# A change to a kernel

A Trainium2 kernel in raw Bass. Each change is traced through the code before it is run; then its result is given, and at the end why.

## The inputs

From the reference program:

~~~python
D_MODEL = 1024
BATCH = 1
SEQ = 256
DEPTH = 2
MEM_LEN = 256
HEAD_DIM = 64
MIX_WIDTH = 2 * D_MODEL
SSD_WIDTH = MIX_WIDTH // 2
RWKV_WIDTH = MIX_WIDTH - SSD_WIDTH
SSD_HEADS = SSD_WIDTH // HEAD_DIM
SSD_GROUPS = 2
SSD_STATE = 128
SSD_CONV = 4
SSD_CHUNK = 128
SSD_XBC = SSD_WIDTH + 2 * SSD_GROUPS * SSD_STATE
SSD_IN = SSD_WIDTH + SSD_XBC + SSD_HEADS
RWKV_HEADS = RWKV_WIDTH // HEAD_DIM
RWKV_DECAY_LORA = 64
RWKV_ICLR_LORA = 64
RWKV_GATE_LORA = 128
RWKV_IN = 3 * RWKV_WIDTH + RWKV_DECAY_LORA + RWKV_ICLR_LORA + RWKV_GATE_LORA
EVEN_IN = SSD_IN + RWKV_IN
MOBA_HEADS = D_MODEL // HEAD_DIM
MOBA_BLOCK = 256
MOBA_TOPK = 3
MOBA_QBLOCK = 128
XATTN_HEADS = 4
XATTN_HEAD_DIM = D_MODEL // XATTN_HEADS
FFN_RAW = -(-8 * D_MODEL // 3)
FFN_HIDDEN = -(-FFN_RAW // 256) * 256
N_EVEN = (DEPTH + 1) // 2
N_ODD = DEPTH // 2
DEEPNORM_ALPHA = (2 * DEPTH) ** 0.25
DEEPNORM_BETA = (8 * DEPTH) ** -0.25
LN_EPS = 1e-5
RMS_EPS = 1e-5
RWKV_LNX_EPS = 64e-5
GRID_W = 64
def setup_inputs(seed=0):
    out = dict(first_inputs(seed))
    for name, value in second_inputs(seed + 1).items():
        if name != "x":
            out[name + "_2"] = value
    return out
def setup_inputs(seed=0):
    import zlib
    import numpy as np
    out = dict(_drawn_inputs(seed))
    spreads = {}
    factors = {'ada_b_2': 3.432,
     'norm_mix_2': 6.793,
     'norm_ffn_2': 6.605,
     'conv_b1_2': 8.0,
     'conv_dw_b_2': 8.0,
     'conv_norm_2': 8.0}
    for name, (base, spread) in spreads.items():
        noise = np.random.default_rng([zlib.crc32(name.encode()), seed]).standard_normal(out[name].shape)
        drawn = base * np.exp(spread * noise) if base else spread * noise
        out[name] = jnp.asarray(drawn.astype(out[name].dtype))
    for name, factor in factors.items():
        out[name] = (out[name] * factor).astype(out[name].dtype)
    return out
~~~

## The kernel

This version passes the check below. Parts that the changes do not touch are left out, as marked.

~~~python
import itertools
import math
from contextlib import ExitStack
import numpy as np
import concourse.bass as bass
from concourse import mybir
F32 = mybir.dt.float32
F32R = mybir.dt.float32r
ACT = mybir.ActivationFunctionType
ALU = mybir.AluOpType
AX = mybir.AxisListType
P = 128
# ... lines 13 to 15 left out
C = 128
# ... lines 17 to 39 left out
    ("cond", 16), ("ada_b", 96), ("norm_mix", 16), ("norm_ffn", 16), ("conv_b1", 16),
    ("conv_dw", CONV_W * 8), ("conv_dw_b", 8), ("conv_norm", 8), ("heads", 2), ("decay", 8),
]
VOFF, _o = {}, 0
for _n, _c in VECTORS:
    VOFF[_n] = (_o, _c)
# ... lines 46 to 52 stand in the diff
    out = {"ident": s == t, "ones": np.ones((P, P)), "ones_model": np.full((P, P), 1 / D),
           "ones_half": np.full((P, P), 1 / 512), "head_sum": s // HD == t // HD,
           "head_mean": (s // HD == t // HD) / HD, "upper_strict": s < t, "upper": s <= t}
    for k in range(7):
        b = 1 << k
# ... lines 58 to 63 stand in the diff
    q = np.arange(P)[:, None, None] + P * np.arange(2)[None, :, None]
    k = np.arange(T)[None, None, :]
    return np.where(k <= q, 0.0, NEG).astype(np.float32).reshape(P, 2 * T)
def retention_constants():
    m, t = np.arange(T)[:, None], np.arange(T)[None, :]
    fwd = np.concatenate([t + T - m, np.abs(t - m)])
    bwd = np.concatenate([T - t + m, np.abs(t - m)])
    seen_f, seen_b = (m <= t), (m >= t)
    def tiles(a):
        return a.reshape(-1, P, T).transpose(1, 0, 2).reshape(P, -1)
# ... lines 74 to 82 left out
    return dist.astype(np.float32), np.concatenate(order, axis=1).astype(np.float32)
# ... lines 84 to 112 left out
class Marks:
# ... lines 114 to 116 left out
    def sem(self, group):
        if group not in self.sems:
            self.sems[group] = self.ctx.enter_context(self.nc.semaphore(group))
            self.count[group] = 0
        return self.sems[group]
    def up(self, group, label=None, by=1):
        sem = self.sem(group)
        self.count[group] += by
        if label is not None:
            assert label not in self.values, label
            self.values[label] = (group, self.count[group])
        return sem, by
# ... lines 129 to 132 left out
    def prev(self, group):
        return self.sem(group), self.count[group]
    def at(self, label):
        if self.known is None:
            return self.sem("unknown_yet"), 1
        group, n = self.known[label]
        assert n > 0, label
        return self.sem(group), n
def cols(ap, n):
    return ap.rearrange("p (t o) -> p t o", o=1).broadcast_to([ap.shape[0], ap.shape[1], n])
def rows(ap, t):
    return ap.rearrange("p (o n) -> p o n", o=1).broadcast_to([ap.shape[0], t, ap.shape[1]])
def tiles(ap, n):
    return ap.rearrange("p (t n) -> p t n", n=n)
def at(ap, j, width):
    return ap[:, j * width:(j + 1) * width]
class Kernel:
    def __init__(self, nc, ctx, dram, out, marks):
# ... lines 151 to 155 left out
        self.con = self.new("constants", P * len(CONSTS))
# ... lines 157 to 181 left out
    def cc(self, name):
        return self.con[:, COFF[name]:COFF[name] + P]
    def bank(self, i, lo=0, n=512):
        return self.psum[:, i, lo:lo + n]
# ... lines 186 to 210 left out
    def bank(self, j):
        return self.bank0 + j // self.halves % self.depth * self.nb
# ... lines 213 to 232 left out
def act_piece(k, upto):
    act, m = k.act, k.m
    while k.hi_at < min(upto + 1, PARTS * len(k.rounded)):
# ... lines 236 to 241 left out
        act.activation(k.piece_hi[p % PIECES][:, 0:hi - lo], k.ring[s % RING][:, lo:hi], ACT.Copy).then_inc(*m.up("piece_hi"))
# ... lines 243 to 261 left out
        ins = pe.matmul(out, l, r, start=start and q == 0, stop=stop and q == 2)
# ... lines 263 to 285 left out
def pe_tiles(k, L, half):
    pe, n = k.pe, L.n
    for kk in range(4 * half, 4 * half + 4):
        after(k, pe, *L.parts_from(kk))
        for mt in range(2):
            p = (PARTS * L.first + 2 * half + mt) % PIECES
# ... lines 292 to 311 left out
        ins = pe_tiles(k, L, part // 2) if by == 2 else pe_piece(k, L, j, part)
        ins.then_inc(*m.up("piece_used", by=by))
        next(ops, None)
def pe_warm(k, n, bank=7):
# ... lines 316 to 354 left out
class Start:
# ... lines 356 to 368 left out
    def act(self):
        k, m, act = self.k, self.k.m, self.k.act
        act.dma_start(self.wdt[:, :], k.dram["w_dt"]).then_inc(*m.up("load_w_dt", "load.w_dt", 16))
        act.dma_start(k.con[:, :], k.dram["consts"]).then_inc(*m.up("load_consts", "load.consts", 16))
        act.dma_start(self.w2a2[:, :], k.dram["w2a2"]).then_inc(*m.up("load_w2a2", "load.w2a2", 16))
        act.wait_ge(*m.at("load.x"))
        act.activation(self.xs.hi[:, :], k.X[:, :], ACT.Copy).then_inc(*m.up("start_act", "x.hi"))
        act.wait_ge(*m.at("load.vectors"))
        act.activation(self.scond[:, :], k.vv("cond"), ACT.Silu).then_inc(*m.up("start_act", "silu_cond"))
    def dve(self):
# ... lines 379 to 387 left out
        dve.wait_ge(*m.prev("start_dve"))
        dve.wait_ge(*m.at("silu_cond"))
        dve.tensor_copy(tiles(k.cond32[:, :], 32)[:, :, 0:2], tiles(self.scond[:, :], 2)).then_inc(*m.up("start_dve", "cond32"))
class Ssd:
# ... lines 392 to 460 left out
    def act_slot(self, slot):
# ... lines 462 to 476 left out
        for n, a, c, g in self.units:
            if slot == a + 1 and c == 0:
                act.wait_ge(*m.at(f"ssd.cb{n}"))
                act.activation(self.bt[n][:, :], k.bank(2, 160, P), ACT.Copy).then_inc(*m.up("ssd_act", f"ssd.bt{n}"))
# ... lines 481 to 492 left out
            if slot == a + 4 and c == 0:
                act.wait_ge(*m.at(f"ssd.s_p{n}"))
                act.activation(self.S0[:, g * 512:g * 512 + 512], k.bank(2), ACT.Copy).then_inc(*m.up("ssd_act", f"ssd.s{n}"))
                yield
    def dve_slot(self, slot):
        k, m, dve = self.k, self.k.m, self.k.dve
        d16 = self.d16
        def chain():
            dve.wait_ge(*m.prev("ssd_dve"))
        if slot == 0:
            after(k, dve, "ssd.dt_raw", "load.vectors")
            dve.tensor_scalar(d16[0], k.psum[0:16, 2, 0:T], self.heads[:, 0:1], None, ALU.add).then_inc(*m.up("ssd_dve"))
# ... lines 505 to 509 left out
        if slot == 1:
            dve.wait_ge(*k.m.at("ssd.enabs"))
            dve.tensor_scalar(d16[2], d16[1], 1.0, None, ALU.add).then_inc(*m.up("ssd_dve", "ssd.enabs1"))
            yield
        if slot == 2:
            dve.wait_ge(*k.m.at("ssd.ln"))
            dve.tensor_scalar(d16[2], d16[2], -1.0, 1e-30, ALU.add, ALU.max).then_inc(*m.up("ssd_dve"))
# ... lines 517 to 519 left out
        if slot == 3:
# ... lines 521 to 527 left out
            dve.tensor_tensor(d16[0], d16[0], d16[3], ALU.add).then_inc(*m.up("ssd_dve"))
            yield
        if slot == 4:
# ... lines 531 to 535 left out
            for c in range(NC):
                s_ = slice(c * C, c * C + C)
                ins = dve.tensor_tensor_scan(d16[4][:, s_], d16[2][:, s_], d16[1][:, s_], 0.0, ALU.mult, ALU.add)
# ... lines 539 to 561 left out
    def dve_convolve(self, t):
# ... lines 563 to 567 left out
        for w in range(4):
            src, wk = xb3[:, t:t + 1, w:w + T], k.vec[:, oc + w * XBC_T + t:oc + w * XBC_T + t + 1]
            if w == 0:
                dve.tensor_scalar(o, src, wk, k.vec[:, ob + t:ob + t + 1], ALU.mult, ALU.add).then_inc(*m.up("conv_dve"))
            else:
                dve.wait_ge(*m.prev("conv_dve"))
                dve.scalar_tensor_tensor(o, src, wk, o, ALU.mult, ALU.add).then_inc(*m.up("conv_dve", f"ssd.conv{t}" if w == 3 else None))
            if w % 2:
                yield
    def dve_differences(self, n, a, c, g):
# ... lines 578 to 580 left out
        if g == 0:
            dve.wait_ge(*m.prev("ssd_dve"))
            dve.tensor_copy(dT[:, :], k.psum[:, 2, 0:32]).then_inc(*m.up("ssd_dve"))
        dve.tensor_tensor(self.cb[n % 2][:, :], k.bank(2, 32, C), k.cc("upper"), ALU.mult).then_inc(*m.up("ssd_dve", f"ssd.cb{n}"))
        dve.wait_ge(*m.prev("ssd_dve"))
# ... lines 586 to 592 left out
        dve.wait_ge(*m.prev("ssd_dve"))
# ... lines 594 to 615 left out
    def dve_sum(self, n, a, c, g):
        k, m, dve = self.k, self.k.m, self.k.dve
        dve.wait_ge(*m.at(f"ssd.yp{n}"))
        for hh in range(2):
# ... lines 620 to 622 left out
            dve.tensor_tensor(o, o, y, ALU.add).then_inc(*m.up("ssd_dve", f"ssd.y{n}" if hh else None))
            yield
    def pe_tail(self):
# ... lines 626 to 628 left out
        for g in range(2):
            for kk in range(4):
                ins = pe.matmul(k.bank(7, g * T, T), k.cc("ones_half"), at(k.norm_tiles, 4 * g + kk, T), start=kk == 0, stop=kk == 3)
# ... lines 632 to 645 left out
    def dve_tail(self):
# ... lines 647 to 653 left out
        dve.wait_ge(*m.prev("ssd_dve"))
# ... lines 655 to 660 left out
class InProj:
# ... lines 662 to 673 left out
    def act(self):
# ... lines 675 to 677 left out
        for j, (kind, r) in enumerate(IN_ORDER):
# ... lines 679 to 688 left out
            elif kind == "xbc":
                act.activation(tiles(st.XBC[:, :], T + 3)[:, 2 * r:2 * r + 2, 3:T + 3], tiles(res, T), ACT.Copy).then_inc(*m.up("out_act", f"in.out{j}"))
                m.name(f"xbc{r}", "out_act")
            else:
                for t in (2 * r, 2 * r + 1):
                    ins = act.activation(tile_of(st.rs, t), tile_of(res, t % 2), ACT.Copy, scale=self.keep[:, t:t + 1])
                ins.then_inc(*m.up("out_act", f"kept{r}"))
    def act_beside(self, j):
        k, m, act = self.k, self.k.m, self.k.act
        if j == 12:
            lo = self.rwkv.lo
            act.wait_ge(*m.at("in.out10"))
            act.activation(lo[0:64, :], lo[0:64, :], ACT.Tanh).then_inc(*m.up("rwkv_act", "rwkv.tanh"))
# ... lines 702 to 705 left out
    def dve(self):
# ... lines 707 to 711 left out
        dve.tensor_scalar(self.keep[:, :], k.vv("mu"), -1.0, 1.0, ALU.mult, ALU.add).then_inc(*m.up("start_dve", "keep"))
        for j, (kind, r) in enumerate(IN_ORDER):
# ... lines 714 to 719 left out
            if kind == "rw":
                dve.wait_ge(*m.at(f"kept{r}"))
                for t in (2 * r, 2 * r + 1):
                    o = st.rs[:, t * T + 1:t * T + T]
                    ins = dve.scalar_tensor_tensor(o, tile_of(L.result(j), t % 2)[:, 0:T - 1], k.vec[:, omu + t:omu + t + 1], o, ALU.mult, ALU.add)
# ... lines 725 to 730 left out
class Ada:
    def __init__(self, k):
        self.k = k
        self.at = range(len(k.order), len(k.order) + M_ADA.slabs)
# ... lines 735 to 737 left out
        self.sel = k.con[:, COFF["cond_sum"]:COFF["cond_sum"] + 2]
# ... lines 739 to 756 left out
    def act(self):
        k, m, act = self.k, self.k.m, self.k.act
        for u in range(M_ADA.slabs):
            act.wait_ge(*m.at(f"ada.read{u}"))
            act.activation(self.rows[u % 2][:, :], k.bank(6 + u % 2, 0, 256), ACT.Copy).then_inc(*m.up("ada_act", f"ada.row{u}"))
            yield
            yield
    def dve(self):
        k, m, dve = self.k, self.k.m, self.k.dve
        for u in range(M_ADA.slabs):
# ... lines 767 to 769 left out
            dve.tensor_tensor(tiles(at(k.mods, u, 4), 2), tiles(k.bank(6 + u % 2, 256, 4), 2), bias, ALU.add).then_inc(*m.up("ada_dve", f"ada.out{u}"))
# ... lines 771 to 778 left out
    for part in parts:
        yield from part
class Pair:
    def __init__(self, k, p):
        self.p = p
        self.EX, self.DE, self.AR, self.KB = k.new("exp", T), k.new("decay", T), k.new("a_r", 4 * C), k.new("k_b", 2 * T)
        self.VP, self.TR = k.new("v_pair", T), k.new("by_token", 4 * P)
# ... lines 786 to 797 stand in the diff
        self.k, self.st, self.ssd = k, st, ssd
        n8 = DT * T
        k.top = st.behind_rs
        self.ada = Ada(k)
        self.Rr, self.Kr, self.Vr = st.rs[:, 0:n8], st.rs[:, n8:2 * n8], st.rs[:, 2 * n8:3 * n8]
        self.lo, self.gl = st.rs[:, 24 * T:25 * T], st.rs[:, 25 * T:26 * T]
        self.SG, self.CS, self.KK, self.BV = (k.new(n, n8) for n in ("sig_w", "cum", "kk", "b_vec"))
# ... lines 805 to 814 left out
    def pe_lora(self, b):
# ... lines 816 to 821 left out
        ins.then_inc(*m.up("rwkv_pe", f"rwkv.lora{b}"))
    def act_lora(self, b):
# ... lines 824 to 826 left out
        for i in range(4):
            kk = b % 2 * 4 + i
            act.activation(tile_of(dst, kk), k.bank(4 + b % 2 * 2 + i // 2, i % 2 * T, T), ACT.Sigmoid,
                           bias=k.vv(bias, kk, 1)).then_inc(*m.up("rwkv_act", f"rwkv.{label}{kk}"))
            yield
    def dve_scans(self, tt):
        k, m, dve = self.k, self.k.m, self.k.dve
        for t in tt:
            dve.wait_ge(*m.at(f"rwkv.sg{t}"))
            for q in (2 * t, 2 * t + 1):
                ins = dve.tensor_tensor_scan(self.CS[:, q * C:q * C + C], self.on[:, :], self.SG[:, q * C:q * C + C], 0.0, ALU.mult, ALU.add)
            ins.then_inc(*m.up("rwkv_dve"))
            yield
    def pe_prepare(self):
# ... lines 841 to 843 left out
        for kk in range(DT):
            ins = pe.matmul(k.bank(kk // 2, kk % 2 * T, T), k.cc("head_sum"), tile_of(self.SQ, kk), start=True, stop=True)
        ins.then_inc(*m.up("rwkv_pe", "rwkv.kk_norm"))
        pe.wait_ge(*m.at("rwkv.bv7"))
        pe_warm(k, 10, 6)
    def act_prepare(self):
        k, m, act, st = self.k, self.k.m, self.k.act, self.st
        act.wait_ge(*m.at("rwkv.kk_raw"))
        act.activation(self.SQ[:, :], self.KK[:, :], ACT.Square).then_inc(*m.up("rwkv_act", "rwkv.kk_sq"))
        for b in (2, 3):
            in_turn(self.act_lora(b))
        act.activation(self.gl, self.gl, ACT.Sigmoid).then_inc(*m.up("rwkv_act", "rwkv.gl"))
        act.wait_ge(*m.at("rwkv.kk_max"))
        act.activation(self.SQ[:, :], self.SQ[:, :], ACT.Ln).then_inc(*m.up("rwkv_act"))
        act.wait_ge(*m.prev("rwkv_act"))
        act.activation(self.SQ[:, :], self.SQ[:, :], ACT.Exp, scale=-0.5).then_inc(*m.up("rwkv_act", "rwkv.kk_inv"))
        act.wait_ge(*m.at(f"rwkv.prepared{DT - 1}"))
        act.activation(self.fac[:, :], self.edge[:, :].rearrange("p (w t c) -> p w t c", w=2, c=2)[:, 1, :, 0], ACT.Exp,
                       scale=-KAPPA).then_inc(*m.up("rwkv_act", "rwkv.fac"))
    def pool_prepare(self):
        k, m, pool = self.k, self.k.m, self.k.pool
        pool.wait_ge(*m.at(f"rwkv.bv{DT - 1}"))
        pool.tensor_scalar(self.AK[:, :], self.BV[:, :], -1.0, None, ALU.add).then_inc(*m.up("rwkv_pool"))
        pool.wait_ge(*m.prev("rwkv_pool"))
        pool.tensor_tensor(tiles(self.AK[:, :], T), tiles(self.AK[:, :], T), cols(k.vv("k_a"), T), ALU.mult).then_inc(*m.up("rwkv_pool", "rwkv.ak"))
    def dve_prepare(self):
        k, m, dve = self.k, self.k.m, self.k.dve
        def chain():
            dve.wait_ge(*m.prev("rwkv_dve"))
        after(k, dve, "shifted", "ssd.end_in")
        dve.tensor_tensor(tiles(self.KK[:, :], T), tiles(self.Kr, T), cols(k.vv("k_k"), T), ALU.mult).then_inc(*m.up("rwkv_dve", "rwkv.kk_raw"))
# ... lines 875 to 877 left out
        dve.tensor_copy(self.edge[:, 0:16], q3[:, :, C // 2 - 1]).then_inc(*m.up("rwkv_dve"))
        dve.wait_ge(*k.m.at("rwkv.kk_norm"))
        dve.tensor_scalar(self.SQ[:, :], k.banks(0, 4), 1e-24, None, ALU.max).then_inc(*m.up("rwkv_dve", "rwkv.kk_max"))
        for t in range(DT):
# ... lines 882 to 884 left out
            dve.tensor_tensor(two, two, cols(self.edge[:, 2 * t:2 * t + 2], C), ALU.subtract).then_inc(*m.up("rwkv_dve", f"rwkv.cs{t}"))
        chain()
        e3 = self.edge[:, :].rearrange("p (w t c) -> p w t c", w=2, c=2)
        dve.tensor_tensor(e3[:, 1, :, 0], q3.rearrange("p (t c) n -> p t c n", c=2)[:, :, 0, C - 1], e3[:, 0, :, 1], ALU.add).then_inc(*m.up("rwkv_dve"))
        after(k, dve, "rwkv.kk_inv", "rwkv.ak")
        for t in range(DT):
            kk, bv, kr = (tile_of(a, t) for a in (self.KK, self.BV, self.Kr))
            dve.tensor_tensor(kk, kk, tile_of(self.SQ, t), ALU.mult).then_inc(*m.up("rwkv_dve"))
            dve.scalar_tensor_tensor(kr, tile_of(self.AK, t), 1.0, kr, ALU.add, ALU.mult)
            chain()
            dve.tensor_tensor(bv, bv, kk, ALU.mult).then_inc(*m.up("rwkv_dve", f"rwkv.prepared{t}"))
# ... lines 896 to 901 stand in the diff
            after(k, pe, f"rw{q}.aa", f"rw{q}.v")
            if q > 1:
                pe.wait_ge(*m.at(f"rw{q - 2}.bonus"))
            for c in range(NC):
                for e in range(2):
                    p_ = slice(64 * e, 64 * e + 64)
                    ins = pe.matmul(k.bank(w.b + e, c * 256, 256), KB[p_, T + c * C:T + c * C + C], AR[p_, c * 256:c * 256 + 256], start=True, stop=True)
            ins.then_inc(*m.up("rwkv_pe", f"rw{q}.gb_p"))
            yield
            for j, src in enumerate((VP[:, 0:C], VP[:, C:T], KB[:, 0:C], KB[:, T:T + C])):
                ins = pe.transpose(k.bank(w.b + 2, j * P, P), src, k.cc("ident"))
            ins.then_inc(*m.up("rwkv_pe", f"rw{q}.tr_p"))
            pe.wait_ge(*m.at(f"rw{q}.gb"))
            for c in range(NC):
                for e in range(2):
                    p_ = slice(64 * e, 64 * e + 64)
                    ins = pe.matmul(k.bank(w.b + e, c * 256, 256), KB[p_, c * C:c * C + C], AR[p_, c * 256:c * 256 + 256], start=True, stop=True)
            ins.then_inc(*m.up("rwkv_pe", f"rw{q}.gk_p"))
# ... lines 920 to 926 stand in the diff
                ml = w.ML[:, lev % 2 * 4 * C:(lev % 2 + 1) * 4 * C]
                pe.wait_ge(*m.at(f"rw{q}.ml{lev}"))
# ... lines 929 to 941 stand in the diff
                    ins.then_inc(*m.up("rwkv_pe", f"rw{q}.q{lev}"))
                for u in range(4):
                    ins = pe.matmul(k.bank(w.L2, u * C, C), T1[:, u * C:u * C + C], XT[:, u * C:u * C + C], start=True, stop=True)
                ins.then_inc(*m.up("rwkv_pe", f"rw{q}.qt{lev}"))
                yield
            for c in range(NC):
                v_c, by = TR[:, c * P:c * P + P], (w.L1, w.L2)[c]
                if c == 0:
                    pe.wait_ge(*m.at(f"rw{q}.xt6"))
                else:
                    pe.wait_ge(*m.at(f"rw{q}.st"))
                    pe.matmul(k.bank(w.L0, 0, P), AR[:, 256:256 + C], ST, start=True, stop=False)
                for e in range(2):
                    ins = pe.matmul(k.bank(w.L0, e * 64, 64), w.gk4[:, 2 * e + c, 0, :], v_c[:, e * 64:e * 64 + 64], start=c == 0, stop=e == 1 or c == 0)
                ins.then_inc(*m.up("rwkv_pe", f"rw{q}.r0_p{c}"))
# ... lines 957 to 960 left out
                if c == 0:
                    pe.matmul(k.bank(w.L2, 0, P), TR[:, 256:384], v_c, start=True, stop=False)
                yield
                pe.wait_ge(*m.at(f"rw{q}.r0{c}"))
                for e in range(2):
                    ins = pe.matmul(k.bank(w.L0, 128 + e * 64, 64), XT[:, (2 * e + c) * C:(2 * e + c) * C + C], R0[:, e * 64:e * 64 + 64], start=True, stop=True)
                ins.then_inc(*m.up("rwkv_pe", f"rw{q}.sa_p{c}"))
                yield
                pe.wait_ge(*m.at(f"rw{q}.sa{c}"))
                if c == 0:
                    pe.matmul(k.bank(w.L2, 0, P), TR[:, 384:512], SA, start=False, stop=True).then_inc(*m.up("rwkv_pe", f"rw{q}.st_p"))
                for e in range(2):
                    ins = pe.matmul(k.bank(by, e * P, P), SA, w.gb4[:, 2 * e + c, 1, :], start=False, stop=e == 1)
                ins.then_inc(*m.up("rwkv_pe", f"rw{q}.y_p{c}"))
                yield
            pe.wait_ge(*m.at(f"rw{q}.rk"))
            pe.matmul(k.bank(w.L0, 0, T), k.cc("head_sum"), tile_of(self.KK, q), start=True, stop=True).then_inc(*m.up("rwkv_pe", f"rw{q}.bonus_p"))
            yield
    def act_pairs(self, w):
        k, m, act = self.k, self.k.m, self.k.act
        for q in range(w.p, DT, 2):
# ... lines 982 to 987 left out
            act.activation(w.EX[:, :], cs, ACT.Exp, scale=KAPPA).then_inc(*m.up("rwkv_act", f"rw{q}.ex"))
            act.wait_ge(*m.at(f"rw{q}.de_in"))
            act.activation(w.DE[:, :], w.DE[:, :], ACT.Exp, scale=-KAPPA).then_inc(*m.up("rwkv_act", f"rw{q}.de"))
            act.activation(cs, cs, ACT.Exp, scale=-KAPPA).then_inc(*m.up("rwkv_act", f"rw{q}.er"))
            act.activation(w.VP[:, :], tile_of(self.Vr, q), ACT.Copy).then_inc(*m.up("rwkv_act", f"rw{q}.v"))
            yield
            yield
            act.wait_ge(*m.at(f"rw{q}.tr_p"))
# ... lines 996 to 1006 stand in the diff
                act.wait_ge(*m.at(f"rw{q}.r0_p{c}"))
                act.activation(w.R0, k.bank(w.L0, 0, P), ACT.Copy).then_inc(*m.up("rwkv_act", f"rw{q}.r0{c}"))
                yield
                act.wait_ge(*m.at(f"rw{q}.sa_p{c}"))
                act.activation(w.SA, k.bank(w.L0, 128, P), ACT.Copy).then_inc(*m.up("rwkv_act", f"rw{q}.sa{c}"))
                yield
                yield
            yield
    def dve_pairs(self, w):
        k, m, dve = self.k, self.k.m, self.k.dve
        KB, DE, EX = w.KB, w.DE[:, :], w.EX[:, :]
# ... lines 1018 to 1023 stand in the diff
            dve.tensor_tensor(DE, cs, tile_of(self.SG, q), ALU.subtract).then_inc(*m.up("rwkv_dve", f"rw{q}.de_in"))
            dve.wait_ge(*m.at(f"rw{q}.ex"))
            dve.tensor_tensor(KB[:, 0:T], kr, EX, ALU.mult)
            dve.tensor_tensor(KB[:, T:2 * T], bv, EX, ALU.mult)
            dve.wait_ge(*m.at(f"rw{q}.er"))
            dve.tensor_tensor(w.ar4[:, :, 1, :], tiles(rr, C), tiles(cs, C), ALU.mult)
            dve.scalar_tensor_tensor(w.ar4[:, :, 0, :], tiles(kk, C), -1.0, tiles(DE, C), ALU.mult, ALU.mult).then_inc(*m.up("rwkv_dve", f"rw{q}.aa"))
            yield
            dve.wait_ge(*m.at(f"rw{q}.gb_p"))
            dve.tensor_tensor(tiles(w.GB[:, :], 256), two, rows(up2, 4), ALU.mult).then_inc(*m.up("rwkv_dve", f"rw{q}.gb"))
            dve.wait_ge(*m.prev("rwkv_dve"))
            dve.tensor_tensor(t4, w.gb4[:, :, 0, :], rows(k.cc("lev0"), 4), ALU.mult).then_inc(*m.up("rwkv_dve"))
            dve.wait_ge(*m.prev("rwkv_dve"))
            dve.tensor_tensor(t4, t4, rows(k.cc("ident"), 4), ALU.add).then_inc(*m.up("rwkv_dve", f"rw{q}.xt0"))
# ... lines 1038 to 1048 stand in the diff
                dve.wait_ge(*m.at(f"rw{q}.qt{lev}"))
                dve.tensor_tensor(w.XT[:, :], w.XT[:, :], k.bank(w.L2), ALU.add).then_inc(*m.up("rwkv_dve", f"rw{q}.xt{lev}"))
                yield
            for c in range(NC):
                by = (w.L1, w.L2)[c]
                yield
                yield
                if c == 0:
                    after(k, dve, f"rw{q}.st_p", "rwkv.fac")
                    dve.scalar_tensor_tensor(w.ST, k.bank(w.L2, 0, P), self.fac[:, q:q + 1], k.cc("head_sum"), ALU.mult, ALU.mult).then_inc(*m.up("rwkv_dve", f"rw{q}.st"))
                dve.wait_ge(*m.at(f"rw{q}.y_p{c}"))
                for e in range(2):
                    p_, o = slice(64 * e, 64 * e + 64), q * T + c * C
                    ins = dve.tensor_scalar(self.CS[p_, o:o + C], k.psum[p_, by, e * P:e * P + P], 1.0, None, ALU.mult)
                ins.then_inc(*m.up("rwkv_dve", f"rw{q}.y{c}"))
                yield
# ... lines 1065 to 1070 stand in the diff
            yield
            yield
            yield
            for lev in range(1, 7):
                after(k, pool, *([f"rw{q}.gb"] if lev < 3 else [f"rw{q}.p{lev - 2}"]))
                if lev == 1 and q > 1:
                    pool.wait_ge(*m.at(f"rw{q - 2}.p6"))
                pool.tensor_tensor(tiles(w.ML[:, lev % 2 * 4 * C:(lev % 2 + 1) * 4 * C], C), w.gb4[:, :, 0, :], rows(k.cc(f"lev{lev}"), 4),
                                   ALU.mult).then_inc(*m.up("rwkv_pool", f"rw{q}.ml{lev}"))
                if lev > 1:
# ... lines 1081 to 1088 left out
    def pe_loop(self):
        in_turn(self.pe_pairs(self.pairs[0]), self.skewed(self.pe_pairs(self.pairs[1])), in_row(self.ssd.pe_tail(), self.ada.pe()))
        self.k.m.name("rwkv.loop.pe", "rwkv_pe")
    def act_loop(self):
        in_turn(self.act_pairs(self.pairs[0]), self.skewed(self.act_pairs(self.pairs[1])), in_row(self.ssd.act_tail(), self.ada.act()))
        self.k.m.name("rwkv.loop.act", "rwkv_act")
    def dve_loop(self):
        in_turn(self.dve_pairs(self.pairs[0]), self.skewed(self.dve_pairs(self.pairs[1])), in_row(self.ssd.dve_tail(), self.ada.dve()))
        self.k.m.name("rwkv.loop.dve", "rwkv_dve")
# ... lines 1098 to 1101 left out
    def pe_finish(self):
# ... lines 1103 to 1116 left out
        ins.then_inc(*m.up("rwkv_pe", "rwkv.g"))
# ... lines 1118 to 1120 left out
    def heads_of(self, src, h, label):
        k = self.k
        for kk in self.HALVES[h]:
            ins = k.pe.matmul(k.bank(4 + kk // 2, kk % 2 * T, T), k.cc("head_mean"), tile_of(src, kk), start=True, stop=True)
        ins.then_inc(*k.m.up("rwkv_pe", label))
    def act_finish(self):
        k, m, act, st = self.k, self.k.m, self.k.act, self.st
        after(k, act, "ssd.end", "rwkv.loop.pe", "rwkv.loop.dve", "rwkv.loop.pool")
        act.activation(self.msA.hi[:, :], st.mix[:, :], ACT.Copy).then_inc(*m.up("rwkv_act", "rwkv.ms_hi"))
        act_round(k, self.A.first)
        for h in range(2):
            w = slice(h * 4 * T, h * 4 * T + 4 * T)
            act.wait_ge(*m.at(f"rwkv.y_c{h}"))
            act.activation(self.SG[:, w], self.CS[:, w], ACT.Square).then_inc(*m.up("rwkv_act", f"rwkv.y_sq{h}"))
        act_round(k, self.A.first + 1)
        for h in range(2):
            w = slice(h * 4 * T, h * 4 * T + 4 * T)
            act.wait_ge(*m.at(f"rwkv.yv{h}"))
            act.activation(self.BV[:, w], k.banks(4 + 2 * h, 2), ACT.Ln, bias=k.eps[:, 4:5]).then_inc(*m.up("rwkv_act", f"rwkv.y_ln{h}"))
        act.wait_ge(*m.prev("rwkv_act"))
        for h in range(2):
            w = slice(h * 4 * T, h * 4 * T + 4 * T)
            act.activation(self.BV[:, w], self.BV[:, w], ACT.Exp, scale=-0.5).then_inc(*m.up("rwkv_act", f"rwkv.y_r{h}"))
        act_round(k, self.A.first + 2)
        act_round(k, self.A.first + 3)
        for t in range(DT):
# ... lines 1147 to 1149 left out
            act.activation(tile_of(self.msB.hi, t), tile_of(self.CS, t), ACT.Copy).then_inc(*m.up("rwkv_act", f"rwkv.hi{t}"))
    def dve_finish(self):
        k, m, dve, st = self.k, self.k.m, self.k.dve, self.st
        first = self.A.first
        def take(r):
            dve.wait_ge(m.sem("piece_used"), self.A.last_piece(r))
            xs = at(k.X, r, 2 * T)
            dve.scalar_tensor_tensor(xs, xs, ALPHA, self.A.result(r), ALU.mult, ALU.add).then_inc(*m.up("out_dve", f"mixa.out{r}"))
        after(k, dve, "rwkv.loop.pe", "rwkv.loop.act", "rwkv.loop.pool", "rwkv.ms_hi")
        dve.tensor_tensor(self.msA.lo[:, :], st.mix[:, :], self.msA.hi[:, :].bitcast(F32), ALU.subtract).then_inc(*m.up("rwkv_dve", "rwkv.ms_lo"))
        for h in range(2):
            w = slice(h * 4 * T, h * 4 * T + 4 * T)
            dve.wait_ge(*k.m.at(f"rwkv.ym{h}"))
            dve.tensor_tensor(self.CS[:, w], self.CS[:, w], k.banks(4 + 2 * h, 2), ALU.subtract).then_inc(*m.up("rwkv_dve", f"rwkv.y_c{h}"))
        dve_rest(k, first)
        for t in range(DT):
            kk = tile_of(self.KK, t)
            dve.tensor_scalar(kk, kk, k.vv("lnx_b", t, 1), None, ALU.add).then_inc(*m.up("rwkv_dve"))
        dve_rest(k, first + 1)
        take(0)
        for t in range(DT):
            y = tile_of(self.CS, t)
            dve.wait_ge(*k.m.at(f"rwkv.y_r{t // 4}"))
            dve.tensor_tensor(y, y, tile_of(self.BV, t), ALU.mult).then_inc(*m.up("rwkv_dve"))
            dve.wait_ge(*m.prev("rwkv_dve"))
            dve.scalar_tensor_tensor(y, y, k.vv("lnx_g", t, 1), tile_of(self.KK, t), ALU.mult, ALU.add).then_inc(*m.up("rwkv_dve"))
# ... lines 1176 to 1179 left out
        for t in range(DT):
            y = tile_of(self.CS, t)
            dve.tensor_tensor(y, y, k.bank(4 + t // 2, t % 2 * T, T), ALU.mult).then_inc(*m.up("rwkv_dve", f"rwkv.y{t}"))
# ... lines 1183 to 1185 left out
        for t in range(DT):
            dve.wait_ge(*k.m.at(f"rwkv.hi{t}"))
            dve.tensor_tensor(tile_of(self.msB.lo, t), tile_of(self.CS, t), tile_of(self.msB.hi, t).bitcast(F32), ALU.subtract).then_inc(*m.up("rwkv_dve", f"rwkv.lo{t}"))
# ... lines 1189 to 1191 left out
class Residual:
# ... lines 1193 to 1206 left out
    def dve(self, beside=None):
# ... lines 1208 to 1210 left out
        def take(r, res):
# ... lines 1212 to 1214 left out
            dve.scalar_tensor_tensor(xs, xs, self.alpha, res, ALU.mult, ALU.add).then_inc(*m.up("out_dve", f"{L.name}.out{r}"))
# ... lines 1216 to 1218 left out
class Norm:
# ... lines 1220 to 1223 left out
        self.source, self.bank = source, bank
# ... lines 1225 to 1241 left out
    def pe_mean(self, g):
        k, (ts, *written) = self.k, self.groups[g]
        after(k, k.pe, *written)
        for i, t in enumerate(ts):
            ins = k.pe.matmul(k.bank(4, 0, self.n), k.cc("ones_model"), self.src(t), start=g == 0 and i == 0,
                              stop=g == len(self.groups) - 1 and i == len(ts) - 1)
        ins.then_inc(*k.m.up("norm_pe", f"{self.name}.mean{g}"))
    def pe_var(self, u):
# ... lines 1250 to 1252 left out
        for t in ts:
            ins = k.pe.matmul(k.bank(self.bank, lo, self.sq_n), k.cc("ones_model"), self.slot(t, self.sq_n), start=t == 0, stop=t == DT - 1)
# ... lines 1255 to 1327 left out
    def act_high(self, t):
# ... lines 1329 to 1331 left out
        if self.silu:
            act.activation(self.dst(t), self.slot(t, n), ACT.Silu).then_inc(*m.up("norm_act", f"{nm}.y{t}"))
            act.wait_ge(*m.prev("norm_act"))
# ... lines 1335 to 1438 left out
class CrossAttention:
# ... lines 1440 to 1443 left out
        self.S, self.PT, self.st = k.new("probs", 8 * T), k.new("probs_t", 8 * T), k.new("stats", 16)
# ... lines 1445 to 1463 left out
        for qt in range(2):
# ... lines 1465 to 1471 left out
        for qt in range(2):
# ... lines 1473 to 1484 left out
    def act(self):
        k, m, act, nm = self.k, self.k.m, self.k.act, self.nm
        act_round(k, self.XQ.first)
        def take_q(r, res):
            act.activation(at(self.Q, r, 512), res, ACT.Copy).then_inc(*m.up("out_act", f"{nm}.xq.out{r}"))
# ... lines 1490 to 1508 left out
    def act_exp(self, h):
        k, m, act, nm, st = self.k, self.k.m, self.k.act, self.nm, self.st
        act.wait_ge(*m.at(f"{nm}.mx{h}"))
        for qt in range(2):
            i = 2 * h + qt
            act.activation(self.S[:, i * T:(i + 1) * T], k.bank(4 + h, qt * T, T), ACT.Exp, bias=st[:, i:i + 1], scale=256 ** -0.5,
                           accum_out=st[:, 8 + i:9 + i]).then_inc(*m.up("att_act", f"{nm}.e{h}" if qt else None))
            yield
    def act_turn(self, h):
        k, m, act, nm = self.k, self.k.m, self.k.act, self.nm
        act.wait_ge(*m.at(f"{nm}.pt_p{h}"))
        act.activation(at(self.PT, h, 512), k.bank(4 + h), ACT.Copy).then_inc(*m.up("att_act", f"{nm}.pt{h}"))
    def act_high(self, h):
        k, m, act, nm = self.k, self.k.m, self.k.act, self.nm
        act.wait_ge(*m.at(f"{nm}.o_p{h}"))
        act.activation(at(self.O.hi, h, 512), k.bank(4 + h), ACT.Copy).then_inc(*m.up("att_act", f"{nm}.o_hi{h}"))
# ... lines 1525 to 1545 left out
    def dve_max(self, h):
# ... lines 1547 to 1550 left out
        dve.wait_ge(*m.prev("att_dve"))
        dve.tensor_scalar(mx, mx, -256 ** -0.5, None, ALU.mult).then_inc(*m.up("att_dve", f"{nm}.mx{h}"))
    def dve_divide(self, h):
# ... lines 1554 to 1557 left out
        dve.wait_ge(*m.prev("att_dve"))
# ... lines 1559 to 1563 left out
class Ffn:
# ... lines 1565 to 1573 left out
    def act(self):
        k, m, act, n, nm = self.k, self.k.m, self.k.act, self.n, self.nm
        act_round(k, self.L.first)
        def take(r, res):
# ... lines 1578 to 1582 left out
            act.activation(at(self.h.hi, r, n), pr, ACT.Copy).then_inc(*m.up("ffn_act", f"{nm}.hi{r}"))
# ... lines 1584 to 1594 left out
class Moba:
# ... lines 1596 to 1600 left out
        self.S, self.PT = ([k.new(f"{n}{i}", 2 * self.W) for i in range(4)] for n in ("probs", "probs_t"))
# ... lines 1602 to 1607 left out
    def bank(self, i):
        return (4, 6, 0, 2)[i % 4]
# ... lines 1610 to 1642 left out
        for qt in range(2):
# ... lines 1644 to 1665 left out
    def act(self):
# ... lines 1667 to 1669 left out
        def take_q(r, res):
            act.activation(at(self.Q, r, 512), res, ACT.Copy).then_inc(*m.up("out_act", f"mo.q.out{r}"))
        def take_k(r, res):
            act.activation(at(self.K, r, 512), res, ACT.Copy).then_inc(*m.up("out_act", f"mo.k.out{r}"))
# ... lines 1674 to 1676 left out
        for j in range(4):
            act_slot(k, self.LV, j, self.act_beside(j))
            act.wait_ge(m.sem("piece_used"), self.LV.last_piece(j))
            act.activation(tiles(self.Vt[:, :], D)[:, :, j * 256:j * 256 + 256], tiles(self.LV.result(j), 256), ACT.Copy).then_inc(*m.up("out_act", f"mo.v.out{j}"))
# ... lines 1681 to 1692 left out
    def act_exp(self, i):
        k, m, act = self.k, self.k.m, self.k.act
        act.wait_ge(*m.at(f"mo{i}.mx"))
        for qt in range(2):
# ... lines 1697 to 1700 left out
            ins.then_inc(*m.up("att_act", f"mo{i}.e{qt}"))
            yield
    def act_turn(self, i):
        k, m, act = self.k, self.k.m, self.k.act
        act.wait_ge(*m.at(f"mo{i}.pt_p"))
        act.activation(tiles(self.PT[i % 4][:, :], self.W), self.scores(i), ACT.Copy).then_inc(*m.up("att_act", f"mo{i}.pt"))
    def act_high(self, i):
        k, m, act = self.k, self.k.m, self.k.act
        after(k, act, f"mo{i}.o_p", "mo.v.multiplied")
        act.activation(at(self.split.hi, i, T), k.bank(self.bank(i), 0, T), ACT.Copy).then_inc(*m.up("att_act", f"mo{i}.hi"))
# ... lines 1711 to 1732 left out
    def dve_max(self, i):
# ... lines 1734 to 1737 left out
        mask = self.am[:, 0:P].rearrange("p (e b n) -> p e b n", e=1, b=1).broadcast_to([P, 2, 2, P])
        dve.tensor_tensor(diagonal, diagonal, mask, ALU.add).then_inc(*m.up("att_dve"))
        dve.wait_ge(*m.prev("att_dve"))
        for qt in range(2):
            dve.tensor_reduce(self.maxima(i, qt), s[:, :, qt * P:P + 2 * qt * P], AX.X, ALU.max).then_inc(*m.up("att_dve"))
        dve.wait_ge(*m.prev("att_dve"))
        mx = self.st[:, 8 * i:8 * i + 4]
        dve.tensor_scalar(mx, mx, -HD ** -0.5, None, ALU.mult).then_inc(*m.up("att_dve", f"mo{i}.mx"))
    def dve_divide(self, i):
# ... lines 1747 to 1750 left out
        dve.wait_ge(*m.prev("att_dve"))
        s = tiles(self.S[i % 4][:, :], self.W)
        for qt in range(2):
            w = slice(qt * P, P + 2 * qt * P)
            dve.tensor_tensor(s[:, :, w], s[:, :, w], cols(self.sums(i, qt), P + qt * P), ALU.mult).then_inc(*m.up("att_dve", f"mo{i}.pr{qt}"))
# ... lines 1756 to 1759 left out
class Memory:
# ... lines 1761 to 1764 left out
    def slabs(self, layer, i, source):
# ... lines 1766 to 1769 left out
        def take_k(j):
            k.act.activation(at(self.Kall, first + j, 512), L.result(j), ACT.Copy).then_inc(*k.m.up("out_act", f"{L.name}.out{j}"))
        def take_v(j):
            to = tiles(self.Vall[:, :], D)[:, :, (first + j) * 256:(first + j) * 256 + 256]
            k.act.activation(to, tiles(L.result(j), 256), ACT.Copy).then_inc(*k.m.up("out_act", f"{L.name}.out{j}"))
# ... lines 1775 to 1779 left out
    def act(self):
        k, m = self.k, self.k.m
        k.act.wait_ge(*m.at("load.mem"))
        k.act.activation(self.Mx.hi[:, :], self.Kall[:, :], ACT.Copy).then_inc(*m.up("mem_act", "mem.hi"))
# ... lines 1784 to 1794 left out
def dve_gains(k):
    dve, m = k.dve, k.m
    for layer in range(2):
        for i, (gain, part) in enumerate((("norm_mix", 0), ("norm_ffn", 3))):
            g = k.gains[:, 16 * (2 * layer + i):16 * (2 * layer + i) + 16]
            dve.tensor_scalar(g, mod(k, layer, part + 1), 1.0, None, ALU.add).then_inc(*m.up("norm_dve"))
            dve.wait_ge(*m.prev("norm_dve"))
# ... lines 1802 to 1805 left out
class Gated:
# ... lines 1807 to 1814 left out
    def dve(self):
# ... lines 1816 to 1819 left out
        def take(r, res):
            g = k.mods[:, self.layer * 96 + self.part * 16 + r * 2 * mo:self.layer * 96 + self.part * 16 + (r + 1) * 2 * mo]
            if r:
                dve.wait_ge(*m.prev("out_dve"))
            dve.tensor_tensor(tiles(tm, T), tiles(res, T), cols(g, T), ALU.mult).then_inc(*m.up("out_dve", f"{L.name}.out{r}"))
            dve.wait_ge(*m.prev("out_dve"))
            dve.tensor_tensor(at(self.R, r, width), at(self.R, r, width), tm, ALU.add).then_inc(*m.up("out_dve", f"{L.name}.sum{r}"))
        dve_linear(k, L, take)
        m.name(f"{L.name}.done", "out_dve")
class GatedX:
# ... lines 1830 to 1837 left out
    def dve(self):
        k, m, dve, L = self.k, self.k.m, self.k.dve, self.L
        dve_rest(k, L.first)
        def take(r, res):
            o = self.layer * 96 + self.part * 16 + 1 + 2 * r
            dve.scalar_tensor_tensor(at(k.X, r, T), res, k.mods[:, o:o + 1], at(k.X, r, T), ALU.mult, ALU.add).then_inc(*m.up("out_dve", f"{L.name}.out{r}"))
# ... lines 1844 to 1846 left out
class Conv:
# ... lines 1848 to 1891 left out
    def act(self):
# ... lines 1893 to 1902 left out
        for q, part in enumerate(self.of_pe):
            for t in range(CONV_W):
# ... lines 1905 to 1907 left out
                act.activation(self.diag[i % self.DIAG][:, :], k.cc("ident"), ACT.Copy, scale=self.tap(t, part[0])).then_inc(*m.up("conv_act", f"cv.diag{i}"))
# ... lines 1909 to 1923 left out
    def dve_taps(self):
        k, m, dve = self.k, self.k.m, self.k.dve
        for part in self.of_dve:
# ... lines 1927 to 1931 left out
            dve.tensor_scalar(a, self.src(0, part), self.tap(0, c), k.vv("conv_dw_b", c, 1), ALU.mult, ALU.add).then_inc(*m.up("conv_dve"))
            yield
            for t in range(1, CONV_W):
                dve.wait_ge(*m.prev("conv_dve"))
                dve.scalar_tensor_tensor(a, self.src(t, part), self.tap(t, c), a, ALU.mult, ALU.add).then_inc(*m.up("conv_dve"))
                yield
    def dve(self):
# ... lines 1939 to 1947 left out
        for j in range(L.m.slabs):
# ... lines 1949 to 1954 left out
            dve.scalar_tensor_tensor(self.yp3[:, 2 * j:2 * j + 2, PAD:PAD + T], tiles(L.result(j)[:, 0:w2], T), k.vec[:, ob + j:ob + j + 1],
                                     tiles(at(self.sg, j % 4, w2), T), ALU.add, ALU.mult).then_inc(*m.up("out_dve", f"cv.c1.out{j}"))
# ... lines 1957 to 2474 left out
~~~

## The check

Each version is built for the chip and then run in the instruction-level simulator with its race detector on. The run must end, and the outputs must be finite and agree with the reference within bounds. A version can fail by a data race, a semaphore race, a deadlock, NaN or inf, wrong values, a read of memory that it has not written, or a refusal by the build. The simulator fills memory that was never written with NaN and refuses most reads of bytes that still belong to an earlier tile.

## Change 1, to the kernel above

~~~diff
--- before.py
+++ after.py
@@ -46,7 +46,7 @@
     _o += _c
 NVEC = _o
 CONSTS = ["ident", "ones", "ones_model", "ones_half", "head_sum", "head_mean", "upper_strict", "upper",
-          "lev0"] + [f"lev{k}" for k in range(1, 7)] + ["swap", "cond_sum"]
+          "lev0"] + [f"lev{k}" for k in range(1, 7)] + ["swap", "cond_sum", "block", "fold"]
 COFF = {n: i * P for i, n in enumerate(CONSTS)}
 def shape_constants():
     s, t = np.arange(P)[:, None], np.arange(P)[None, :]
@@ -58,6 +58,8 @@
         lev = (s // (2 * b) == t // (2 * b)) & (s % (2 * b) < b) & (t % (2 * b) >= b)
         out[f"lev{k}"] = lev
     out["cond_sum"] = (s % 32 == t) & (t < 2)
+    out["block"] = s // 32 == t // 32
+    out["fold"] = s % 32 == t
     out["swap"] = np.where(s == t + 64, -1.0, 0.0) + np.where(t == s + 64, 1.0, 0.0)
     return np.concatenate([out[n].astype(np.float32) for n in CONSTS], axis=1)
 def attention_masks():
@@ -786,12 +788,14 @@
         self.GB, self.GK, self.ML = k.new("gram_b", 8 * C), k.new("gram_k", 8 * C), k.new("level", 8 * C)
         self.XI, self.XT, self.T1 = k.new("inv", 4 * C), k.new("inv_t", 4 * C), k.new("prod", 4 * C)
         self.R0, self.SA, self.ST = self.EX[:, 0:P], self.EX[:, P:2 * P], self.VP[:, 0:P]
+        self.XIF, self.T1F, self.XTF = self.EX[:, 0:P], self.EX[:, P:2 * P], self.VP[:, P:2 * P]
         self.b = 3 * p
         self.L0, self.L1, self.L2 = self.b, self.b + 1, self.b + 2
         self.ar4 = self.AR[:, :].rearrange("p (c w n) -> p c w n", c=2, w=2)
         self.gb4, self.gk4 = (tiles(g[:, :], C).rearrange("p (q w) n -> p q w n", w=2) for g in (self.GB, self.GK))
 def tile_of(a, t):
     return a[:, t * T:t * T + T]
+FOLD = 32
 class Rwkv:
     SKEW = 11
     def __init__(self, k, st, ssd):
@@ -896,6 +900,7 @@
     def pe_pairs(self, w):
         k, m, pe = self.k, self.k.m, self.k.pe
         AR, KB, VP, TR, XI, XT, T1, R0, SA, ST = w.AR, w.KB, w.VP, w.TR, w.XI, w.XT, w.T1, w.R0, w.SA, w.ST
+        fold = k.con[:, COFF["fold"]:COFF["fold"] + FOLD]
         after(k, pe, "rwkv.kk_max", "rwkv.bv7")
         for q in range(w.p, DT, 2):
             yield
@@ -920,7 +925,7 @@
             yield
             after(k, pe, f"rw{q}.tr", f"rw{q}.xt0")
             for u in range(4):
-                ins = pe.transpose(k.bank(w.b + 2, u * C, C), XT[:, u * C:u * C + C], k.cc("ident"))
+                ins = pe.matmul(k.bank(w.b + 2, u * FOLD, FOLD), XT[:, u * C:u * C + C], fold, start=True, stop=True)
             ins.then_inc(*m.up("rwkv_pe", f"rw{q}.xi_p"))
             yield
             for lev in range(1, 7):
@@ -929,13 +934,29 @@
                 pe.wait_ge(*m.at(f"rw{q}.x{lev - 1}"))
                 if lev == 1:
                     pe.wait_ge(*m.at(f"rw{q}.gk"))
+                if lev < 5:
+                    for u in range(4):
+                        ins = pe.matmul(k.bank(w.L0, u * FOLD, FOLD), ml[:, u * C:u * C + C], w.XIF[:, u * FOLD:u * FOLD + FOLD], start=True, stop=True)
+                    ins.then_inc(*m.up("rwkv_pe", f"rw{q}.p{lev}"))
+                    yield
+                    pe.wait_ge(*m.at(f"rw{q}.t{lev}"))
+                    if lev > 1:
+                        pe.wait_ge(*m.at(f"rw{q}.xt{lev - 1}"))
+                    for u in range(4):
+                        ins = pe.matmul(k.bank(w.L1, u * FOLD, FOLD), XT[:, u * C:u * C + C], w.T1F[:, u * FOLD:u * FOLD + FOLD], start=True, stop=True)
+                    ins.then_inc(*m.up("rwkv_pe", f"rw{q}.q{lev}"))
+                    pe.wait_ge(*m.at(f"rw{q}.spread{lev}"))
+                    for u in range(4):
+                        ins = pe.matmul(k.bank(w.L2, u * FOLD, FOLD), T1[:, u * C:u * C + C], w.XTF[:, u * FOLD:u * FOLD + FOLD], start=True, stop=True)
+                    ins.then_inc(*m.up("rwkv_pe", f"rw{q}.qt{lev}"))
+                    yield
+                    continue
                 for u in range(4):
                     ins = pe.matmul(k.bank(w.L0, u * C, C), ml[:, u * C:u * C + C], XI[:, u * C:u * C + C], start=True, stop=True)
                 ins.then_inc(*m.up("rwkv_pe", f"rw{q}.p{lev}"))
                 yield
                 pe.wait_ge(*m.at(f"rw{q}.t{lev}"))
-                if lev > 1:
-                    pe.wait_ge(*m.at(f"rw{q}.xt{lev - 1}"))
+                pe.wait_ge(*m.at(f"rw{q}.xt{lev - 1}"))
                 if lev < 6:
                     for u in range(4):
                         ins = pe.matmul(k.bank(w.L1, u * C, C), XT[:, u * C:u * C + C], T1[:, u * C:u * C + C], start=True, stop=True)
@@ -996,11 +1017,14 @@
             act.activation(w.TR[:, :], k.bank(w.b + 2), ACT.Copy).then_inc(*m.up("rwkv_act", f"rw{q}.tr"))
             yield
             act.wait_ge(*m.at(f"rw{q}.xi_p"))
-            act.activation(w.XI[:, :], k.bank(w.b + 2), ACT.Copy).then_inc(*m.up("rwkv_act", f"rw{q}.x0"))
+            act.activation(w.XIF, k.bank(w.b + 2, 0, 4 * FOLD), ACT.Copy).then_inc(*m.up("rwkv_act", f"rw{q}.x0"))
             yield
             for lev in range(1, 7):
                 act.wait_ge(*m.at(f"rw{q}.p{lev}"))
-                act.activation(w.T1[:, :], k.bank(w.L0), ACT.Copy).then_inc(*m.up("rwkv_act", f"rw{q}.t{lev}"))
+                if lev < 5:
+                    act.activation(w.T1F, k.bank(w.L0, 0, 4 * FOLD), ACT.Copy).then_inc(*m.up("rwkv_act", f"rw{q}.t{lev}"))
+                else:
+                    act.activation(w.T1[:, :], k.bank(w.L0), ACT.Copy).then_inc(*m.up("rwkv_act", f"rw{q}.t{lev}"))
                 yield
                 yield
             for c in range(NC):
@@ -1018,6 +1042,7 @@
         two = k.psum[:, w.b:w.b + 2, :].rearrange("p b (c n) -> p (b c) n", n=256)
         up2 = k.con[:, COFF["upper_strict"]:COFF["upper_strict"] + 2 * C]
         t4 = tiles(w.XT[:, :], C)
+        half = tiles(w.T1[:, 0:8 * FOLD], 2 * FOLD)
         for q in range(w.p, DT, 2):
             cs, rr, kr, bv, kk = (tile_of(a, q) for a in (self.CS, self.Rr, self.Kr, self.BV, self.KK))
             dve.wait_ge(*m.prev("rwkv_dve"))
@@ -1038,11 +1063,28 @@
             yield
             dve.wait_ge(*m.at(f"rw{q}.gk_p"))
             dve.tensor_tensor(tiles(w.GK[:, :], 256), two, rows(up2, 4), ALU.mult).then_inc(*m.up("rwkv_dve", f"rw{q}.gk"))
+            dve.tensor_tensor(half, t4[:, :, 0:2 * FOLD], t4[:, :, 2 * FOLD:], ALU.add).then_inc(*m.up("rwkv_dve"))
+            dve.wait_ge(*m.prev("rwkv_dve"))
+            dve.tensor_tensor(tiles(w.XTF, FOLD), half[:, :, 0:FOLD], half[:, :, FOLD:], ALU.add).then_inc(*m.up("rwkv_dve"))
             dve.scalar_tensor_tensor(kk, rr, k.vv("r_k", q, 1), kr, ALU.mult, ALU.mult).then_inc(*m.up("rwkv_dve", f"rw{q}.rk"))
             yield
             yield
             for lev in range(1, 7):
-                yield
+                if lev < 5:
+                    dve.wait_ge(*m.at(f"rw{q}.t{lev}"))
+                    self.spread(w.T1, w.T1F).then_inc(*m.up("rwkv_dve", f"rw{q}.spread{lev}"))
+                yield
+                if lev < 5:
+                    dve.wait_ge(*m.at(f"rw{q}.q{lev}"))
+                    dve.tensor_tensor(w.XIF, w.XIF, k.bank(w.L1, 0, 4 * FOLD), ALU.add).then_inc(*m.up("rwkv_dve", f"rw{q}.x{lev}" if lev < 4 else None))
+                    dve.wait_ge(*m.at(f"rw{q}.qt{lev}"))
+                    dve.tensor_tensor(w.XTF, w.XTF, k.bank(w.L2, 0, 4 * FOLD), ALU.add).then_inc(*m.up("rwkv_dve"))
+                    dve.wait_ge(*m.prev("rwkv_dve"))
+                    if lev == 4:
+                        self.spread(w.XI, w.XIF).then_inc(*m.up("rwkv_dve", f"rw{q}.x{lev}"))
+                    self.spread(w.XT, w.XTF).then_inc(*m.up("rwkv_dve", f"rw{q}.xt{lev}"))
+                    yield
+                    continue
                 if lev < 6:
                     dve.wait_ge(*m.at(f"rw{q}.q{lev}"))
                     dve.tensor_tensor(w.XI[:, :], w.XI[:, :], k.bank(w.L1), ALU.add).then_inc(*m.up("rwkv_dve", f"rw{q}.x{lev}"))
@@ -1065,6 +1107,11 @@
             dve.wait_ge(*m.at(f"rw{q}.bonus_p"))
             dve.tensor_tensor(kk, tile_of(self.Vr, q), k.bank(w.L0, 0, T), ALU.mult).then_inc(*m.up("rwkv_dve", f"rw{q}.bonus"))
             yield
+    def spread(self, whole, folded):
+        k, b = self.k, P // FOLD
+        by_block = folded.rearrange("p (u o n) -> p u o n", o=1, n=FOLD).broadcast_to([P, 4, b, FOLD])
+        mask = k.cc("block").rearrange("p (o b n) -> p o b n", o=1, n=FOLD).broadcast_to([P, 4, b, FOLD])
+        return k.dve.tensor_tensor(whole[:, :].rearrange("p (u b n) -> p u b n", b=b, n=FOLD), by_block, mask, ALU.mult)
     def pool_pairs(self, w):
         k, m, pool = self.k, self.k.m, self.k.pool
         for q in range(w.p, DT, 2):
~~~

### Trace

1. The hunks in order.
 - CONSTS gains "block" and "fold", so `k.con` grows by 256 fp32 columns, or 1 KiB per partition.
 - `shape_constants` defines both.
 - Pair gets aliases XIF=EX[:,0:128], T1F=EX[:,128:256] and XTF=VP[:,128:256]. FOLD is 32.
 - `pe_pairs`: xi_p becomes four 32-column matmuls. Levels 1 to 4 use 32-column operands in banks L0, L1 and L2, with a new wait on spread.
 - `act_pairs`: x0 and t1 to t4 copy 128 columns.
 - `dve_pairs`: two folding adds through T1[:,0:256] into XTF, then spreads and folded updates.
 - `spread` is a new method.

2. Is the algebra right? `lev{k}` has blocks of 2b = 2^(k+1) columns, so level 4 has blocks of 32 and level 5 of 64. Up to level 4 every factor is block diagonal in 32. With F[p,j]=A[p,32*(p//32)+j], a block-diagonal left factor applied to F gives the folded product. `fold` columns 0:32 hold s%32==t, so XT^T @ fold is the folded XI. At level 5 the code is on full XI, XT and T1. `if lev < 5` is therefore the correct boundary.

3. Shapes. `tiles(w.T1[:, 0:256], 64)` is [P,4,64], and t4[:,:,0:64] and t4[:,:,64:] match it. half[:,:,0:32] and half[:,:,32:] match tiles(XTF,32), [P,4,32]. In `spread`, whole is (u=4,b=4,n=32), folded is broadcast to [P,4,4,32], and the mask comes from 128 columns as b=4, n=32. The operands have a partition dim and three free dims, the form of the existing mask `broadcast_to([P, 2, 2, P])`. Each spread has both inputs in SBUF from partition 0; each folded add has one PSUM input. `up2` still spans adjacent upper_strict and upper.

4. XIF and T1F against EX. EX is read by the KB multiplies before aa. x0 follows xi_p, which follows xt0, a later DVE instruction on the FIFO engine, so EX is free. Act rewrites T1F at t2 after p2; PE waited x1 before p2, and x1 follows spread1. R0 is written after r0_p0, behind xt6; SA comes later still. These close.

5. XTF against VP. The second half of VP is read by the PE transposes under tr_p. DVE writes XTF after `dve.wait_ge(*m.at(f"rw{q}.gk_p"))`, and the gk matmuls follow the transposes on PE, where matmuls complete in program order. ST uses the other half. Closed.

6. PSUM.
 - xi_p writes bank b+2 after tr.
 - p1 writes L0 after gk, so DVE has finished reading `two`.
 - q1 writes L1 behind the same wait.
 - qt1 writes L2 after the x0 wait.
 - Level 2: p2 after t1; q2 after x1, which read L1; qt2 after xt1, which follows the L2 read.
 - Level 5: p5 after t4, q5 after x4, qt5 after xt4.
 - The XIF add reads L1 while PE may write L2, a different bank. No collision.

7. T1. spread1 writes T1 and PE reads it for qt1 after `spread1`. spread2 comes after DVE's wait on qt1. At level 5 act writes T1 after p5. PE reached p5 through the x4 wait, which is later than spread4, and after qt4. Closed. For the next q, half is written after DVE waited for qt of level 6.

8. Deadlock, by turns of the generators. PE: slot 1 gb_p, 2 tr_p and gk_p, 3 xi_p, 4 p1, 5 q1 and qt1, 6 p2, and 14 p6. Act: 2 tr, 3 x0, 4 t1, 6 t2. DVE: 1 xt0, 2 gk and folding, 4 spread1, 5 x1 and xt1, 6 spread2, 10 spread4, 11 x4 and xt4. PE slot 5 needs act and DVE slot 4; DVE slot 4 needs act slot 4, which needs PE slot 4. No edge runs to a later turn. Pool's ML still follows p{lev-2}, which is still incremented. No cycle.

9. Same-engine reads on DVE in the levels. XIF is read at level n after q{n}, and PE waited x{n-1} before it. XTF at level 1 is read after qt1, which waited spread1, a later DVE count than the XTF write. Before each spread of XIF or XTF stands `dve.wait_ge(*m.prev("rwkv_dve"))`. spread{lev} of T1F follows t{lev}. These all close.

10. Same-engine read of the first fold. The writer is `dve.tensor_tensor(t4, t4, rows(k.cc("ident"), 4), ALU.add)`, label xt0. The new reader is `dve.tensor_tensor(half, t4[:, :, 0:2 * FOLD], t4[:, :, 2 * FOLD:], ALU.add)`. Between them stand a yield, the wait on gk_p and the GK multiply. Does gk_p imply xt0? PE waits only `rw{q}.gb` before the gk matmuls, and gb is incremented two DVE instructions before xt0. PE's wait on xt0 comes afterwards, before xi_p. So gk_p does not cover it. The GK multiply is not a wait, and the `prev` wait stands after the half write.

11. Can another generator's wait between those two instructions cover it? For q=0, pair 1 is skewed by 11 and idle. The SSD tail and Ada parts have lines left out, so a chance wait there cannot be excluded for q=0. For q=2, DVE spends slots 0 to 3, twelve level turns, six c turns and the bonus turn, so pair 0's slot 1 falls near global turn 24. Pair 1 is then near local slot 13, level 5, which waits on q5 and qt5. Those depend on xt4 and x4, older than pair 0's xt0. No printed wait covers that instance either.

12. Does the order matter? The Trainium skill (Vector engine page) says the DRAIN does not make a same-engine read-after-write safe without a semaphore. It also measures that one intervening DVE op removes the stale read, so silicon values would probably be right with GK between. A race detector that works by semaphores sees no edge. The kernel waits even where an op intervenes: in `dve_prepare`, kk is written, kr is updated, then `chain()` precedes the read of kk. Whether the detector credits the intervening op is not shown.

13. Write-after-read: spread1 overwrites T1 after the XTF add read half, with no wait covering that read. Act similarly reads cs into EX and later overwrites cs with no wait on that read, and DVE is FIFO. This is weaker than step 10.

14. Space: 1 KiB of growth, and the total cannot be formed from the printed lines.

15. Weighing. Algebra, shapes, banks and turn order hold. The one open access is the first fold's read of XT, written by xt0, with no DVE wait at or past xt0's count. It occurs for every q and is met at the first pair. The forecast is a data race on XT, with a pass as the alternative if the intervening GK multiply or an unseen wait is credited.

Verdict before the run: it fails with a data race (chance of passing: 36 in 100).

### Result

The version failed with a data race.

~~~text
RaceCondition: Single-core race (core 0)
READ(inv_t_73_121) without proper synchronization with prior op WRITE(inv_t_73_121) which is DVE instruction #294, but this READ is only synchronized with DVE instructions through #293.
Prior Instruction I-22781 : DVE TensorTensor wait:S[rwkv_dve]>=40 out=[dt.float32@inv_t_73_121_set:[[512, 128], [1, 512]]] in=[dt.float32@inv_t_73_121_set:[[512, 128], [1, 512]], dt.float32@constants_2_50_set:[[2432, 128], [0, 4], [1, 128]]] op=AluOpType.add  update:S[rwkv_dve]++1
Current Instruction I-22784 : DVE TensorTensor out=[dt.float32@prod_74_122_set:[[512, 128], [1, 256]]] in=[dt.float32@inv_t_73_121_set:[[512, 128], [128, 4], [1, 64]], dt.float32@inv_t_73_121_set+64:[[512, 128], [128, 4], [1, 64]]] op=AluOpType.add  update:S[rwkv_dve]++1
~~~

## Trying a fix

Step 10 found this fault. DVE instruction #294 is the write labelled xt0 to `inv_t` (`w.XT`); I-22784 is the first fold, which writes `half` in `prod` (`w.T1`). Its DVE knowledge ends at #293, so a DVE wait past xt0 must precede the fold.

~~~diff
--- before.py
+++ after.py
@@ -1064,4 +1064,5 @@
             dve.wait_ge(*m.at(f"rw{q}.gk_p"))
             dve.tensor_tensor(tiles(w.GK[:, :], 256), two, rows(up2, 4), ALU.mult).then_inc(*m.up("rwkv_dve", f"rw{q}.gk"))
+            dve.wait_ge(*m.prev("rwkv_dve"))
             dve.tensor_tensor(half, t4[:, :, 0:2 * FOLD], t4[:, :, 2 * FOLD:], ALU.add).then_inc(*m.up("rwkv_dve"))
             dve.wait_ge(*m.prev("rwkv_dve"))
~~~

The added wait asks for the whole `rwkv_dve` count so far, which includes xt0 and the GK multiply, both already issued on DVE, so it closes the read for every q without a cycle. It takes no space. The later reads of `half`, XTF and XIF already stand behind waits. What remains is a fault hidden behind the first one, such as a same-engine overwrite of T1 or wrong values; a pass is likely. Chance of passing: 85 in 100.

The patched version failed with a data race.

~~~text
RaceCondition: Single-core race (core 0)
WRITE(prod_74_122) without proper synchronization with prior op READ(prod_74_122) which is DVE instruction #297, but this WRITE is only synchronized with DVE instructions through #296.
Prior Instruction I-22787 : DVE TensorTensor wait:S[rwkv_dve]>=43 out=[dt.float32@v_pair_67_115_set+128:[[256, 128], [1, 128]]] in=[dt.float32@prod_74_122_set:[[512, 128], [64, 4], [1, 32]], dt.float32@prod_74_122_set+32:[[512, 128], [64, 4], [1, 32]]] op=AluOpType.add  update:S[rwkv_dve]++1
Current Instruction I-22792 : DVE TensorTensor wait:S[rwkv_act]>=29 out=[dt.float32@prod_74_122_set:[[512, 128], [1, 512]]] in=[dt.float32@exp_63_111_set+128:[[256, 128], [32, 4], [0, 4], [1, 32]], dt.float32@constants_2_50_set+2176:[[2432, 128], [0, 4], [1, 128]]] op=AluOpType.mult  update:S[rwkv_dve]++1
~~~

### A second try, on top of the first

The first try's fault is gone: the fold's read of `inv_t` passes, and a fault that it hid shows. I-22787 is the second fold, DVE instruction #297, which reads `half` in `prod` (`w.T1`) and writes XTF. I-22792 is the level-1 `self.spread(w.T1, w.T1F)`, which overwrites `prod`; its DVE knowledge ends at #296, the first fold, and its wait on `rwkv_act` (t1) brings nothing later. This is the overwrite of step 13, whose place it named but rated weaker and whose reader it took for the XTF add of the levels. The second fold and the spread, both from the change, set it off. A wait on DVE's own count is needed right before the spread. The updates of XIF, XTF, XI and XT already stand behind q, qt or `prev` waits.

~~~diff
--- before.py
+++ after.py
@@ -1074,4 +1074,5 @@
                 if lev < 5:
                     dve.wait_ge(*m.at(f"rw{q}.t{lev}"))
+                    dve.wait_ge(*m.prev("rwkv_dve"))
                     self.spread(w.T1, w.T1F).then_inc(*m.up("rwkv_dve", f"rw{q}.spread{lev}"))
                 yield
~~~

The wait covers #297 and every earlier counted DVE instruction, so the spread may overwrite `half`; levels 2 to 4 get the same wait, which also covers the spread before. It asks only for increments that DVE has already issued, so it adds no cycle and no space. DVE's other reads and overwrites in the levels were recounted and found covered. Wrong values, or an access in a left-out line, remain the risk, and a pass is likely. Chance of passing: 84 in 100.

The patched version passed the check.

The run confirms both added waits together; the patched version was not run on a chip. The patch cures both faults, but at levels 2 to 4 the second wait adds order not needed: T1's previous spread is already covered through `qt`, while `prev` also waits for `xt{lev-1}`. `if lev == 1:` would do. The last cause misreads step 13: "after the XTF add read half" is the second fold, the sole reader of `half`.

## Why change 1 failed

The rule, from the two messages: a DVE read, or overwrite, needs a wait that reaches the DVE writer, or reader, before it, or an explicit drain between the two. Before the change, XT's next DVE access stood behind qt1, which PE issues after its xt0 wait, and DVE never touched T1.

The Trainium skill's Vector engine page agrees that DRAIN alone makes no read safe after a write. It also measures that one intervening DVE op removes the stale read. The GK multiply stands between, so by that measurement the first fold would likely read right on trn2; this was not run on a chip.

The trace in hindsight. The forecast was right. Step 10 decided it, by showing that `gk_p` implies gb and not xt0. Step 11 rested on left-out lines for q=0, and step 12 left open whether the detector credits the GK multiply; the first message settles that it does not. It also shows that no hidden wait covers the instance reported, likely q=0. Step 15's "It occurs for every q" goes further than one message shows.

Step 13 found the second fault but ranked it weaker on DVE's FIFO order; the second message shows that this order does not satisfy the checker either. Both messages are about DVE: the ACT overwrite of `cs` that step 13 cites stands in the kernel that passed, so they do not extend the rule to it. So step 7's "Closed" for T1 was too early, and step 15's "The one open access" was false. The patched version supplies both waits.

To carry over. When a new Vector instruction reads a buffer that the same engine wrote, or overwrites one that it read, find the highest DVE count that its waits imply, following each cross-engine wait to what the other engine itself awaited. Neither an intervening DVE instruction nor DVE's FIFO order satisfied this checker here, though the Vector engine page measures that an intervening op removes the stale read on trn2.
